# A change to a kernel

A Trainium2 kernel in raw Bass. Each change is traced through the code before it is run; then its result is given, and at the end why.

## The inputs

From the reference program:

~~~python
D_MODEL = 2048
BATCH = 1
SEQ = 256
DEPTH = 1
N_MIXERS = 3
D_FF = 4 * D_MODEL
D_PLE = 256
NORM_EPS = 1e-6
LN_EPS = 1e-5
NEG = -1e30
NSA_HEADS = 16
NSA_KV_HEADS = 4
NSA_HPG = NSA_HEADS // NSA_KV_HEADS
NSA_HEAD_DIM = D_MODEL // NSA_HEADS
NSA_CMP_LEN = 32
NSA_CMP_STRIDE = 16
NSA_CMP_HIDDEN = NSA_HEAD_DIM
NSA_SEL_LEN = 64
NSA_SEL_TOPK = 16
NSA_SEL_LOCAL = 2
NSA_WINDOW = 512
NSA_Q_BLOCK = 32
NSA_FORCE = 1e9
NSA_IN_WIDTH = NSA_HEADS * NSA_HEAD_DIM + 6 * NSA_KV_HEADS * NSA_HEAD_DIM + 3 * NSA_HEADS
CONV_WIDTH = 31
CONV_INNER = D_MODEL
GLA_HEADS = 4
GLA_DK = D_MODEL // 2 // GLA_HEADS
GLA_DV = D_MODEL // GLA_HEADS
GLA_GATE_RANK = 16
GLA_GATE_NORM = 16.0
GLA_CHUNK = 64
GLA_IN_WIDTH = 2 * GLA_HEADS * GLA_DK + 2 * GLA_HEADS * GLA_DV + GLA_GATE_RANK
MIX_WIDTH = D_MODEL
BLOCK = 128
EPS = 1e-6
SWA_HEADS = 16
SWA_KV_HEADS = 2
SWA_HEAD_DIM = 64
SWA_GROUP = SWA_HEADS // SWA_KV_HEADS
WINDOW = 128
REL_BUCKETS = 32
REL_MAX_DIST = 128
MLA_HEADS = 8
def setup_inputs(seed=0):
    out = dict(first_inputs(seed))
    for name, value in second_inputs(seed + 1).items():
        if name != "x":
            out[name + "_2"] = value
    return out
def setup_inputs(seed=0):
    import zlib
    import numpy as np
    out = dict(_drawn_inputs(seed))
    spreads = {}
    factors = {'norm_mix': 8.0,
     'norm_ffn': 3.435,
     'norm_ple': 200.0,
     'norm_final': 2.675,
     'nsa_cmp_pos_k': 8.0,
     'nsa_cmp_pos_v': 8.0,
     'b_mod_2': 3.643,
     'attn_norm_g_2': 8.0,
     'swa_sinks_2': 26.67,
     'rel_bias_2': 3.228,
     'mla_q_norm_g_2': 8.0,
     'mla_kv_norm_g_2': 8.0,
     'mlp_norm_g_2': 6.149,
     'final_norm_g_2': 21.9}
    for name, (base, spread) in spreads.items():
        noise = np.random.default_rng([zlib.crc32(name.encode()), seed]).standard_normal(out[name].shape)
        drawn = base * np.exp(spread * noise) if base else spread * noise
        out[name] = __import__('jax').numpy.asarray(drawn.astype(out[name].dtype))
    for name, factor in factors.items():
        out[name] = (out[name] * factor).astype(out[name].dtype)
    return out
~~~

## The kernel

This version passes the check below. Parts that the changes do not touch are left out, as marked.

~~~python
from contextlib import ExitStack, contextmanager
import concourse.bass as bass
from concourse import mybir
import numpy as np
F32 = mybir.dt.float32
F32R = mybir.dt.float32r
BF16 = mybir.dt.bfloat16
ALU = mybir.AluOpType
ACT = mybir.ActivationFunctionType
AX = mybir.AxisListType
P = 128
S = 256
D = 2048
T = S // P
KC = D // P
BANKS = KC // 2
NW = 512
# ... lines 18 to 22 left out
NSA_HEADS, NSA_G, DH = 16, 4, 128
HPG = NSA_HEADS // NSA_G
CMP_LEN, CMP_STRIDE = 32, 16
N_CMP = (S - CMP_LEN) // CMP_STRIDE + 1
CPAD = 32
SWA_HEADS, SWA_KV, SWA_D, WINDOW, BUCKETS = 16, 2, 64, 128, 32
MLA_HEADS, Q_RANK, KV_RANK, NOPE, ROPE, VD = 8, 384, 128, 128, 64, 128
QK = NOPE + ROPE
GT = 3 * P
SLOTS = 4
RAW = 2048
# ... lines 34 to 38 left out
    def at(self, sem, ahead=0):
        v = self.n.get(sem, 0) + ahead
        return self.reg * self.per[sem] + v if self.reg is not None and self.per.get(sem) else v
    def next(self, sem, k=1):
        self.n[sem] = self.n.get(sem, 0) + k
        return self.at(sem)
@contextmanager
def loop(engine, counts, trips, per):
    before = dict(counts.n)
# ... lines 48 to 55 left out
def program(nc, a):
    with ExitStack() as ctx:
        base = (nc.sbuf_base + 63) // 64 * 64
        cursor = [base]
        def place(name, shape, dt=F32, at=None):
            size = int(np.prod(shape[1:])) * (2 if dt == BF16 else 4)
            where = cursor[0] if at is None else at
            if at is None:
                cursor[0] += (size + 31) // 32 * 32
            assert where + size <= nc.sbuf_usable_end, (name, where + size)
            return nc.alloc_sbuf_tensor_at(name, shape, dt, offset=where)
# ... lines 67 to 70 left out
        raw = place("raw", [P, SLOTS, RAW])
        upper = place("upper", [P, SLOTS, SPLIT], F32R)
        lower = place("lower", [P, SLOTS, SPLIT], F32R)
        xs = place("xs", [P, KC, 2, S], F32R)
        h = place("h", [P, T, D])
        work = area(8192)
        half = place("half", [P, 4, S], at=work)
        summed = place("summed", [P, 4, S], at=work + 4096)
# ... lines 79 to 84 stand in the diff
        U = area(43008)
        modraw = place("modraw", [P, 2, D], at=M)
# ... lines 87 to 89 left out
        blk = place("blk", [P, CMP_LEN, NSA_G, N_CMP], at=G)
        vcmp = place("vcmp", [P, NSA_HEADS, DH], at=G)
        cprob = place("cprob", [P, T, NSA_HEADS, CPAD], at=G + 8192)
        cprobT = place("cprobT", [P, NSA_G, S], at=G + 12288)
        pin = place("pin", [P, 2, 2, S], F32R, at=G)
        hidden = place("hidden", [P, KC, 2, S], F32R, at=U)
        heads = place("heads", [P, 32, S], at=U)
        vtok = place("vtok", [P, 2, T, NW], at=U + 32768)
# ... lines 98 to 117 left out
        gain1 = place("gain1", [P, D], at=G)
        gain2 = place("gain2", [P, D], at=G + 8192)
        toe = [half, summed]
        ident = place("ident", [P, P])
        flip = place("flip", [P, P])
        ones = place("ones", [P, P])
        ident_b = place("ident_b", [P, P], BF16)
        causal_b = place("causal_b", [P, P], BF16)
        vcol = place("vcol", [P, 2 * P + CMP_LEN])
        modcol = place("modcol", [P, 6, KC])
        silu_c = place("silu_c", [P, KC])
        gates = place("gates", [P, T, 3 * NSA_HEADS])
# ... lines 130 to 132 left out
        norm = place("norm", [P, 3, 4])
        affine = place("affine", [P, KC])
        angle = place("angle", [P, 2, T, ROPE // 2])
        sinks = place("sinks", [P, SWA_HEADS])
        eps = place("eps", [P, 1])
# ... lines 138 to 146 stand in the diff
        landed = [sem(f"landed{i}") for i in range(SLOTS)]
        upper_ready, lower_ready, step_used = sem("upper_ready"), sem("lower_ready"), sem("step_used")
        direct_used = sem("direct_used")
        half_copied, evacuated = sem("half_copied"), sem("evacuated")
        squared, hidden_upper, hidden_ready = sem("squared"), sem("hidden_upper"), sem("hidden_ready")
        mod_landed = [sem(f"mod_landed{i}") for i in range(2)]
        mod_added, mod_summed, mod_stored = sem("mod_added"), sem("mod_summed"), sem("mod_stored")
        x_landed = [sem(f"x_landed{i}") for i in range(T)]
        rows_landed, aux_landed, consts = sem("rows_landed"), sem("aux_landed"), sem("consts")
        rows_turned, cols_ready, c_sigmoid, c_ready = sem("rows_turned"), sem("cols_ready"), sem("c_sigmoid"), sem("c_ready")
        bias_placed, bias_sum, bias_table, bias_stored = sem("bias_placed"), sem("bias_sum"), sem("bias_table"), sem("bias_stored")
        h_ready, squares, squares_v, mean_ready = sem("h_ready"), sem("squares"), sem("squares_v"), sem("mean_ready")
        rms_ready, rstd_ready = sem("rms_ready"), sem("rstd_ready")
        scaled_a, scaled_v, turned, x_upper, x_ready = sem("scaled_a"), sem("scaled_v"), sem("turned"), sem("x_upper"), sem("x_ready")
        mod_cols = sem("mod_cols")
# ... lines 162 to 171 stand in the diff
        toe_landed = [sem(f"toe_landed{i}") for i in range(2)]
        sink_gap = sem("sink_gap")
        lat_squares, lat_rms, lat_scaled, lat_turned, lat_upper, lat_ready = sem("lat_squares"), sem("lat_rms"), sem("lat_scaled"), sem("lat_turned"), sem("lat_upper"), sem("lat_ready")
        v_stored = sem("v_stored")
        roped, heads_turned, heads_copied = sem("roped"), sem("heads_turned"), sem("heads_copied")
        act_step, dve_step, pool_step = sem("act_step"), sem("dve_step"), sem("pool_step")
        stored = sem("stored")
        def chunks(w):
            return w.rearrange("(k p) n -> p k n", p=P)
        w_in, w_out = chunks(a["nsa_w_in"][0]), chunks(a["nsa_w_out"][0])
# ... lines 182 to 187 left out
        NSA_Q = NSA_HEADS * DH
        KV_COLS = {"vs": NSA_Q + 3 * NW, "kw": NSA_Q + 4 * NW, "vw": NSA_Q + 5 * NW, "gates": NSA_Q + 6 * NW}
# ... lines 190 to 200 left out
        NSA_JOBS = [("nsa", g, b) for g in range(NSA_G) for b in range(2)]
# ... lines 202 to 204 left out
        def _(sp):
# ... lines 206 to 212 left out
            def unit(src, K, N, frees=(lower_ready, 2)):
                free_slot()
                release.append(frees)
                slot = st["unit"] % SLOTS
                st["unit"] += 1
                dst = raw[:, slot, 0:K * N].rearrange("p (k n) -> p k n", n=N)
                sp.dma_start(dst, src).then_inc(landed[slot], 16)
# ... lines 220 to 229 left out
            def group(w, col, row=0, n=NW, mods=None):
                for j in range(4):
                    k = row + 4 * j
                    rows = bass.ds(k, 4) if not isinstance(row, int) else slice(k, k + 4)
                    cols = bass.ds(col, n) if not isinstance(col, int) else slice(col, col + n)
                    unit(w[:, rows, cols], 4, n)
                    if mods and j >= 2:
                        mod_unit(*mods[j - 2])
# ... lines 238 to 248 left out
            group(w_in, 0, mods=[mods_of(0), mods_of(1)])
            group(w_in, NW, mods=section_rows(2, 0))
# ... lines 251 to 264 stand in the diff
                mod_unit(*rows_cols)
            with loop(sp, c, NG - 1, {lower_ready: 8, mod_added: 2}) as i:
# ... lines 267 to 272 left out
            def quarter_mods(q):
                rows = [slice((8 + j) % KC * P, ((8 + j) % KC + 1) * P) for j in range(KC)]
# ... lines 275 to 301 left out
        def _(pool):
            c = Counts()
            def link(op):
                op.then_inc(pool_step, 1)
                pool.wait_ge(pool_step, c.next(pool_step))
# ... lines 307 to 319 left out
            for m, fill in ((0, NEG), (1, 0.0)):
                nc.gpsimd.affine_select(out=cmask[:, m], in_=cmask[:, m], compare_op=ALU.is_ge, fill=fill,
                                        base=-(CMP_LEN - 1), pattern=[[P, T], [-CMP_STRIDE, N_CMP]],
                                        channel_multiplier=1)
            nc.gpsimd.tensor_copy(ident_b[:], ident[:]).then_inc(consts, 1)
# ... lines 325 to 329 left out
            nc.gpsimd.memset(table[:], NEG).then_inc(bias_placed, 1)
            pool.wait_ge(bias_table, 1)
            pool.dma_start(scratch, table[:]).then_inc(bias_stored, 16)
            pool.wait_ge(bias_stored, 16)
# ... lines 334 to 345 stand in the diff
        def _(act):
            c = Counts()
            st = dict(unit=0, step=0)
            def link(op):
                op.then_inc(act_step, 1)
                act.wait_ge(act_step, c.next(act_step))
            def split(K, N, spec, first):
                k0, nk, n0, nn = spec
                if first:
                    slot = st["unit"] % SLOTS
                    act.wait_ge(landed[slot], c.next(landed[slot], 16))
                    st["unit"] += 1
                slot = (st["unit"] - 1) % SLOTS
                if st["step"] >= SLOTS:
                    act.wait_ge(step_used, c.at("steps", 1 - SLOTS))
# ... lines 361 to 368 left out
            def group(before=(), n=NW, start=0):
                for s in range(start, 8):
                    split(4, n, std_steps(n)[s % 2], s % 2 == 0)
                    if 2 <= s < 2 + len(before):
                        before[s - 2](s + 1)
            def group_summed(ahead):
                act.wait_ge(step_used, c.at("steps", -ahead))
            def none(ahead):
                c.next("groups")
            def copy_half(parity):
                def f(ahead):
                    group_summed(ahead)
                    act.wait_ge(evacuated, c.at("groups"))
                    nc.scalar.activation(half[:], ps[:, 4 * parity:4 * parity + 4, S:2 * S],
                                         ACT.Copy).then_inc(half_copied, 1)
                    c.next("groups")
                return f
# ... lines 386 to 390 left out
                def f(ahead):
                    act.wait_ge(squared, c.next(squared))
                    nc.scalar.activation(hidden[:, 4 * g:4 * g + 4, 0, :], summed[:],
                                         ACT.Copy).then_inc(hidden_upper, 1)
# ... lines 395 to 447 left out
            def all_evacuated():
                act.wait_ge(evacuated, c.at("groups"))
# ... lines 450 to 456 left out
            nc.scalar.activation(silu_c[:], vcol[:, COL["c"]:COL["c"] + KC], ACT.Sigmoid).then_inc(c_sigmoid, 1)
            group([first_half])
# ... lines 459 to 477 stand in the diff
            act.wait_ge(c_turned, 1)
            nc.scalar.activation(cprobT[:].rearrange("p g s -> p (g s)"), ps[:, 5:7, :].rearrange("p b n -> p (b n)"),
                                 ACT.Copy).then_inc(c_prob, 1)
            def job_exps(n, kind, scale):
                act.wait_ge(bias_ready, c.next(bias_ready))
                if kind == "swa":
                    nc.scalar.activation(stat[:, 4, n % 2, :], stat[:, 4, n % 2, :], ACT.Exp)
                for t in range(T):
                    for j in range(HPG):
                        w = P * (t + 1)
                        src = ps[:, 0, P * j:P * j + P] if t == 0 else ps[:, 1 + j // 2, S * (j % 2):S * (j % 2) + S]
# ... lines 489 to 494 left out
            def job_turned(n):
                act.wait_ge(prob_turned, c.next(prob_turned))
                if n >= 2:
                    act.wait_ge(pv_done, c.next(pv_done))
                nc.scalar.activation(probT[:, n % 2, :], ps[:, 3:6, :].rearrange("p b n -> p (b n)"),
                                     ACT.Copy).then_inc(probT_ready, 1)
            def mix_parts(jobs, n, base):
                kind, i, b = jobs[n]
                if kind == "nsa":
                    return (4 * i, 4, ps[:, 6:8, :].rearrange("p b (c s) -> p (b c) s", s=S)) if b else None
                if kind == "swa":
                    return 2 * i, 2, ps[:, 6 + i % 2, :].rearrange("p (c s) -> p c s", s=S)
                return 8 + 4 * i, 4, ps[:, 6:8, :].rearrange("p b (c s) -> p (b c) s", s=S)
            def attention(jobs, base, scale_of):
                for n in range(len(jobs) + 1):
                    if n < len(jobs):
                        job_exps(base + n, jobs[n][0], scale_of(jobs[n][0]))
                    if n >= 1:
                        part = mix_parts(jobs, n - 1, base)
                        if part:
                            k, m, src = part
                            act.wait_ge(pv_done, base + n)
                            nc.scalar.activation(xs[:, k:k + m, 0, :], src, ACT.Copy).then_inc(mix_upper, 1)
                    if n < len(jobs):
                        job_turned(base + n)
            SCALE = {"nsa": DH ** -0.5, "swa": 1.0, "mla": QK ** -0.5}
            attention(NSA_JOBS, 0, SCALE.get)
            def pin_upper(ahead):
                act.wait_ge(p_turned, 1)
                nc.scalar.activation(pin[:, :, 0, :], ps[:, 2, :].rearrange("p (k s) -> p k s", s=S),
                                     ACT.Copy).then_inc(p_upper, 1)
# ... lines 526 to 560 left out
                def f(ahead):
                    group_summed(ahead)
                    act.wait_ge(evacuated, c.at("groups"))
                    b = 4 * (c.n["groups"] % 2)
                    nc.scalar.activation(half[:].rearrange("p (t a) s -> p t (a s)", t=T), ps[:, b:b + 2, :],
                                         ACT.Sigmoid).then_inc(ple_gate, 1)
                    c.next("groups")
# ... lines 568 to 618 left out
        def _(dve):
            c = Counts()
            st = dict(unit=0, step=0, mod=0)
            def link(op):
                op.then_inc(dve_step, 1)
                dve.wait_ge(dve_step, c.next(dve_step))
# ... lines 625 to 657 left out
            def group(before=(), n=NW, mods=None, store=None, at=(3, 6)):
                for s in range(8):
                    split(4, n, std_steps(n)[s % 2], s % 2 == 0)
                    if 2 <= s < 2 + len(before):
                        before[s - 2](s + 1)
                    if s == 3 and store is not None:
                        store_mod(store)
                    if mods is not None and s in at:
                        add_mod(mods + (s == at[1]))
            def group_summed(ahead):
                dve.wait_ge(step_used, c.at("steps", -ahead))
            def done(op):
                op.then_inc(evacuated, 1)
                c.next("groups")
            def own_before():
                if c.n.get("groups", 0):
                    dve.wait_ge(evacuated, c.at("groups"))
            def columns_out(parity, dst):
                def f(ahead):
                    dve.wait_ge(half_copied, c.next(half_copied))
                    done(nc.vector.tensor_tensor(dst, ps[:, 4 * parity:4 * parity + 4, 0:S], half[:], ALU.add))
                return f
            def square(parity):
                def f(ahead):
                    dve.wait_ge(half_copied, c.next(half_copied))
                    done(nc.vector.tensor_tensor(summed[:], ps[:, 4 * parity:4 * parity + 4, 0:S], half[:], ALU.add))
                    own_before()
                    nc.vector.scalar_tensor_tensor(summed[:], summed[:], 0.0, summed[:], ALU.max,
                                                   ALU.mult).then_inc(squared, 1)
                return f
            def lower_hidden(g):
                def f(ahead):
                    dve.wait_ge(hidden_upper, c.next(hidden_upper))
                    nc.vector.tensor_tensor(hidden[:, 4 * g:4 * g + 4, 1, :], summed[:],
                                            hidden[:, 4 * g:4 * g + 4, 0, :], ALU.subtract).then_inc(hidden_ready, 1)
                return f
            def rows_of(parity):
                return ps[:, 4 * parity:4 * parity + 2, :]
# ... lines 696 to 708 left out
            def copy_rows(parity, dst):
                def f(ahead):
                    group_summed(ahead)
                    done(nc.vector.tensor_copy(dst, rows_of(parity)[:, :, 0:dst.shape[-1]]))
                return f
# ... lines 714 to 786 left out
            def nothing(ahead):
                pass
            def bias_table_out(ahead):
                dve.wait_ge(bias_sum, 1)
                dve.wait_ge(bias_placed, 1)
                nc.vector.tensor_copy(table[:, P - 1:2 * P - 1], ps[0:SWA_HEADS, 7, 0:P]).then_inc(bias_table, 1)
            def heads_out(parity, i):
                return columns_out(parity, heads[:, bass.ds(i * 4, 4), :])
            group([heads_out(0, 0)], mods=2)
            per = {"steps": 16, "groups": 2, upper_ready: 16, half_copied: 2, mod_added: 4,
                   mod_landed[0]: 32, mod_landed[1]: 32}
# ... lines 798 to 836 stand in the diff
                op = nc.vector.scalar_tensor_tensor(
                    cprob[:, t, :, 0:N_CMP], ps[:, 7, S * t:S * t + S].rearrange("p (h n) -> p h n", n=16)[:, :, 0:N_CMP],
                    DH ** -0.5, cmask[:, 0, t].unsqueeze(1).to_broadcast([P, NSA_HEADS, N_CMP]), ALU.mult, ALU.add)
            link(op)
# ... lines 841 to 850 stand in the diff
            for t in range(T):
                op = nc.vector.tensor_tensor(cprob[:, t, :, 0:N_CMP], cprob[:, t, :, 0:N_CMP],
                                             cmask[:, 1, t].unsqueeze(1).to_broadcast([P, NSA_HEADS, N_CMP]), ALU.mult)
            link(op)
            nc.vector.tensor_tensor(flat, flat, cstat[:, 2, :].unsqueeze(2).to_broadcast([P, T * NSA_HEADS, N_CMP]),
                                    ALU.mult).then_inc(c_scaled, 1)
            def wide(n):
                return ps[:, 1:3, :].rearrange("p b (h k) -> p (b h) k", k=S)
            def attention(jobs, base):
                for n in range(len(jobs) + 1):
# ... lines 861 to 889 left out
                    if n >= 1:
# ... lines 891 to 894 left out
                        if kind == "swa":
                            k, w, src = 2 * i, 2, ps[:, 6 + i % 2, :].rearrange("p (c s) -> p c s", s=S)
                        else:
                            k, w = (4 * i if kind == "nsa" else 8 + 4 * i), 4
                            src = ps[:, 6:8, :].rearrange("p b (c s) -> p (b c) s", s=S)
# ... lines 900 to 906 stand in the diff
                split_ahead(0, SLOTS - 1)
                pending(SLOTS - 1)
# ... lines 909 to 955 left out
                def f(ahead):
                    sv, hv = half[:].rearrange("p (t a) s -> p t (a s)", t=T), h[:, :, g * NW:(g + 1) * NW]
                    dve.wait_ge(ple_gate, c.next(ple_gate))
                    link(nc.vector.tensor_tensor(sv, sv, embed[:, :, g * NW:(g + 1) * NW], ALU.mult))
                    done(nc.vector.tensor_tensor(hv, sv, hv, ALU.add))
# ... lines 961 to 975 left out
            def scaled_queries(parity, dst):
                def f(ahead):
                    dve.wait_ge(half_copied, c.next(half_copied))
                    done(nc.vector.tensor_tensor(dst, ps[:, 4 * parity:4 * parity + 4, 0:S], half[:], ALU.add))
                    own_before()
                    link(nc.vector.tensor_scalar(dst, dst, SWA_D ** -0.5, None, ALU.mult))
                return f
# ... lines 983 to 988 stand in the diff
                for i, (o, n) in enumerate(((256, Q_RANK), (640, KV_RANK))):
                    link(nc.vector.tensor_tensor_reduce(half[:].rearrange("p a s -> p (a s)")[:, 0:n], tok[:, t, o:o + n],
# ... lines 991 to 1034 left out
            for s in range(2):
# ... lines 1036 to 1038 left out
                dve.wait_ge(evacuated, c.at("groups", 1))
                nc.vector.tensor_copy(vb[:, :, 4 * s:4 * s + 4, :],
                                      ps[:, 4:6, :].rearrange("p t (h d) -> p t h d", d=VD)).then_inc(v_stored, 1)
# ... lines 1042 to 1059 stand in the diff
            last = ffn(gain2, False)
            squares_ahead()
# ... lines 1062 to 1065 left out
        def _(pe):
            c = Counts()
            st = dict(step=0)
            mm = nc.tensor.matmul
# ... lines 1070 to 1082 left out
            def rows(x, par, k, kk, up, low, first, last):
                n = up.shape[-1]
                for t in range(T):
                    out = ps[:, 4 * par + t, 0:n]
                    xu, xl = (x[:, k, j, t * P:(t + 1) * P] for j in range(2))
                    mm(out, xu, up[:, kk, :], start=first, stop=False)
                    mm(out, xu, low[:, kk, :], start=False, stop=False)
                    op = mm(out, xl, up[:, kk, :], start=False, stop=last)
                return op
# ... lines 1092 to 1099 left out
            def group(form, x, n=NW, ready=None, between=None):
                p = st["par"] = (st["par"] + 1) % 2
                bank_free(p)
                for s in range(8):
                    if ready:
                        ready(s)
                    up, low = step(2, n)
                    for kk in range(2):
# ... lines 1108 to 1115 stand in the diff
                b0 = 4 * (1 - p)
                if c.n.get("groups", 0):
                    pe.wait_ge(evacuated, c.at("groups"))
# ... lines 1119 to 1153 left out
            with loop(pe, c, 3, {lower_ready: 16, "groups": 2}):
                group(columns, xs)
                group(columns, xs)
            def sums_and_bias():
# ... lines 1158 to 1204 stand in the diff
                if kind == "swa":
                    pe.wait_ge(toe_landed[i % 2], 16 * (i // 2 + 1))
                for t in range(T):
                    w = P * (t + 1)
                    for j in range(HPG):
                        out = ps[:, 0, P * j:P * j + P] if t == 0 else ps[:, 1 + j // 2, S * (j % 2):S * (j % 2) + S]
                        first = j == 0 if t == 0 else j % 2 == 0
                        hh = HPG * i + j
# ... lines 1213 to 1245 left out
            def mix(n, kind, i, b):
# ... lines 1247 to 1251 left out
                for j in range(HPG):
# ... lines 1253 to 1266 left out
                    op = mm(out[:, P:S], v[1], probT[:, n % 2, 1024 + P * j:1024 + P * j + P], start=False, stop=True,
                            skip_group_check=True)
# ... lines 1269 to 1279 stand in the diff
                mix(base + len(jobs) - 1, *jobs[-1])
            def turn_compressed():
# ... lines 1282 to 1286 left out
                op.then_inc(c_turned, 1)
                pe.wait_ge(c_prob, 1)
            attention(NSA_JOBS, 0, turn_compressed)
            def turn_inputs():
                pe.wait_ge(p_landed, 16)
                for k in range(2):
                    for t in range(T):
                        o = S * k + t * P
                        op = nc.tensor.transpose(ps[:, 2, o:o + P], prow[:, t, k * P:(k + 1) * P], ident[:])
# ... lines 1296 to 1302 stand in the diff
                        group_turned(columns, norms)
                    else:
                        group(columns, xs)
                for g in range(NG):
# ... lines 1307 to 1313 stand in the diff
                    c.next("mods", KC)
                if modulated:
# ... lines 1316 to 1324 left out
            for g in range(NG):
                st["par"] = (st["par"] + 1) % 2
                bank_free(st["par"])
                up, low = step(2, NW)
# ... lines 1329 to 1334 left out
            pe.wait_ge(evacuated, c.at("groups"))
            sum_mod(6 * KC, 0)
# ... lines 1337 to 1344 stand in the diff
                for t in range(T):
                    op = nc.tensor.transpose(ps[:, 4 + k // 2, S * (k % 2) + t * P:S * (k % 2) + (t + 1) * P],
# ... lines 1347 to 1350 left out
            for g in range(3):
                st["par"] = (st["par"] + 1) % 2
                bank_free(st["par"])
                for nk in (2, 1):
                    up, low = step(nk, NW)
# ... lines 1356 to 1403 left out
            op.then_inc(heads_turned, 1)
# ... lines 1405 to 1417 stand in the diff
_INS = ["x", "p", "norm_mix", "norm_ffn", "norm_ple", "norm_final", "ffn_w1", "ffn_w2", "ple_w_proj", "ple_w_gate",
# ... lines 1419 to 1422 left out
def shape_constants():
    half_ = ROPE // 2
# ... lines 1425 to 1448 left out
~~~

## The check

Each version is built for the chip and then run in the instruction-level simulator with its race detector on. The run must end, and the outputs must be finite and agree with the reference within bounds. A version can fail by a data race, a semaphore race, a deadlock, NaN or inf, wrong values, a read of memory that it has not written, or a refusal by the build. The simulator fills memory that was never written with NaN and refuses most reads of bytes that still belong to an earlier tile.

## Change 1, to the kernel above

~~~diff
--- before.py
+++ after.py
@@ -79,6 +79,7 @@
         kcmp = place("kcmp", [P, NSA_G, CPAD], at=work + 4096)
         cstat = place("cstat", [P, 3, T * NSA_HEADS], at=work + 4608)
         hid = place("hid", [P, NSA_G, 7 * CPAD], at=work)
+        gsum = place("gsum", [3 * NSA_HEADS, 2, S], at=work + 5120)
         csig = place("csig", [P, NSA_G, N_CMP], at=work + 3584)
         M = area(24576)
         G = area(16384)
@@ -138,9 +139,11 @@
         COL = dict(mix=0, ffn=16, ple=32, attn=48, mlp=64, c=80, q=96, kv=99, b=P, k=P + 96, v=2 * P)
         onehot = place("onehot", [BUCKETS, P], at=U + 40960)
         relb = place("relb", [BUCKETS, SWA_HEADS], at=U + 41472)
-        table = place("table", [SWA_HEADS, GT], at=G)
+        table = place("table", [SWA_HEADS, GT], at=G + 12288)
         tmp = place("tmp", [P, 2, S], at=work)
         ps = ctx.enter_context(nc.psum_tensor("ps", [P, 8, 512], F32))
+        modrow = place("modrow", [6 * KC, P], at=work + 4096)
+        rows_scratch = nc.dram_tensor("modulation_rows", [6 * KC, P], F32).ap()
         scratch = nc.dram_tensor("bias_by_distance", [SWA_HEADS, GT], F32).ap()
         def sem(name):
             return ctx.enter_context(nc.semaphore(name))
@@ -162,10 +165,10 @@
         gain_landed, p_landed, p_turned, p_upper, p_ready = sem("gain_landed"), sem("p_landed"), sem("p_turned"), sem("p_upper"), sem("p_ready")
         pv_done = sem("pv_done")
         ple_gate = sem("ple_gate")
-        diag_ready, diag_spread, gain_row = sem("diag_ready"), sem("diag_spread"), sem("gain_row")
+        mod_turned, mod_rows, mod_rows_stored, gain_row = sem("mod_turned"), sem("mod_rows"), sem("mod_rows_stored"), sem("gain_row")
         blk_ready, cmp_hidden, cmp_sigmoid, hid_ready = sem("blk_ready"), sem("cmp_hidden"), sem("cmp_sigmoid"), sem("hid_ready")
         cmp_out, cmp_stored = sem("cmp_out"), sem("cmp_stored")
-        gate_logits, gate_ready = sem("gate_logits"), sem("gate_ready")
+        gate_half, gate_sum, gate_turned, gate_ready = sem("gate_half"), sem("gate_sum"), sem("gate_turned"), sem("gate_ready")
         c_scores, c_shifted, c_exp, c_scaled, c_turned, c_prob = sem("c_scores"), sem("c_shifted"), sem("c_exp"), sem("c_scaled"), sem("c_turned"), sem("c_prob")
         scores, bias_ready, exps, prob_ready = sem("scores"), sem("bias_ready"), sem("exps"), sem("prob_ready")
         prob_turned, probT_ready, mixed, mix_upper, mix_ready = sem("prob_turned"), sem("probT_ready"), sem("mixed"), sem("mix_upper"), sem("mix_ready")
@@ -251,14 +254,13 @@
             with loop(sp, c, 5, {lower_ready: 8, mod_added: 2}) as i:
                 group(w_in, i * NW + 2 * NW, mods=section_rows(i * 2 + 4, 0))
             group(w_in, KV_COLS["kw"], mods=[mods_of(14), mods_of(15)])
-            group(w_in, KV_COLS["vs"])
-            group(w_in, KV_COLS["vw"])
-            unit(w_in[:, :, KV_COLS["gates"]:KV_COLS["gates"] + 48], KC, 48, (lower_ready, 1))
-            for name in ("k", "v"):
+            for name, values in (("k", "vs"), ("v", "vw")):
+                group(w_in, KV_COLS[values])
                 w1 = a[f"nsa_cmp_w1_{name}"][0].rearrange("(l p) n -> p l n", p=P)
                 for u in range(2):
                     unit(w1[:, 16 * u:16 * u + 16, :], 16, P, (direct_used, 1))
                 unit(a[f"nsa_cmp_w2_{name}"][0].rearrange("p (k n) -> p k n", k=1), 1, P, (direct_used, 1))
+            unit(w_in[:, :, KV_COLS["gates"]:KV_COLS["gates"] + 48], KC, 48, (lower_ready, 1))
             group(w_out, 0)
             sp.wait_ge(pv_done, len(NSA_JOBS))
             for rows_cols in section_rows(0, 1):
@@ -334,12 +336,19 @@
             pool.dma_start(prow[:], a["p"][0, 0].rearrange("(t p) f -> p t f", p=P)).then_inc(p_landed, 16)
             pool.wait_ge(step_used, STEPS_FFN)
             pool.dma_start(gainrow[:], a["norm_final"].partition_broadcast(P)).then_inc(gain_landed, 16)
+            pool.wait_ge(mod_rows, 1)
+            pool.dma_start(rows_scratch, modrow[:]).then_inc(mod_rows_stored, 16)
+            pool.wait_ge(mod_rows_stored, 16)
             pool.wait_ge(evacuated, GROUPS_UKV)
             for i in range(4):
                 if i >= 2:
                     pool.wait_ge(scores, len(NSA_JOBS) + i - 1)
                 src = bass.AP(scratch.tensor, 4 * i * GT, [[1, P], [GT, 4], [1, 2 * P]])
                 pool.dma_start(toe[i % 2][:], src).then_inc(toe_landed[i % 2], 16)
+            pool.wait_ge(pv_done, len(NSA_JOBS) + 4)
+            for m, gain in ((2, gain1), (5, gain2)):
+                src = bass.AP(rows_scratch.tensor, m * D, [[0, P], [1, D]])
+                pool.dma_start(gain[:], src).then_inc(gain_row, 16)
             pool.wait_ge(step_used, STEPS_FFN2)
             pool.dma_start(gainrow[:], a["final_norm_g_2"].partition_broadcast(P)).then_inc(gain_landed, 16)
         @block.scalar
@@ -459,19 +468,28 @@
             with loop(act, c, 3, {"steps": 16, "groups": 2, **{l: 32 for l in landed}}):
                 group([copy_half(1)])
                 group([copy_half(0)])
-            group([copy_half(1)])
-            group([none])
-            split(KC, 48, (0, KC, 0, 48), True)
-            none(1)
-            none(1)
-            act.wait_ge(gate_logits, 1)
-            nc.scalar.activation(gates[:], gates[:], ACT.Sigmoid).then_inc(gate_ready, 1)
-            for i in range(2):
+            def direct_units():
                 for _ in range(3):
                     c.next(landed[st["unit"] % SLOTS], 16)
                     st["unit"] += 1
-                act.wait_ge(direct_used, 3 * i + 2)
-                nc.scalar.activation(csig[:], ps[:, 3 * i, 0:NSA_G * N_CMP], ACT.Sigmoid).then_inc(cmp_sigmoid, 1)
+            def hidden_sigmoid(i):
+                def f(ahead):
+                    act.wait_ge(direct_used, 3 * i + 2)
+                    nc.scalar.activation(csig[:], ps[:, 2 + i, 0:NSA_G * N_CMP], ACT.Sigmoid).then_inc(cmp_sigmoid, 1)
+                return f
+            group([copy_half(1)])
+            direct_units()
+            group([hidden_sigmoid(0)])
+            direct_units()
+            split(KC, 48, (0, KC, 0, 48), True)
+            for _ in range(3):
+                none(0)
+            hidden_sigmoid(1)(0)
+            group_summed(0)
+            nc.scalar.activation(gsum[:, 0, :], ps[0:48, 0, S:2 * S], ACT.Copy).then_inc(gate_half, 1)
+            act.wait_ge(gate_turned, 1)
+            nc.scalar.activation(gates[:], ps[:, 1, 0:2 * P].rearrange("p (t n) -> p t n", t=T)[:, :, 0:48],
+                                 ACT.Sigmoid).then_inc(gate_ready, 1)
             act.wait_ge(c_shifted, 1)
             cp = cprob[:].rearrange("p t h n -> p (t h) n")[:, :, 0:N_CMP]
             nc.scalar.activation(cp, cp, ACT.Exp).then_inc(c_exp, 1)
@@ -798,39 +816,40 @@
             with loop(dve, c, 3, per) as i:
                 group([heads_out(1, i * 2 + 1)], mods=i * 4 + 4)
                 group([heads_out(0, i * 2 + 2)], mods=i * 4 + 6)
-            group([heads_out(1, 7), nothing, nothing, bias_table_out], store=0)
-            group([copy_rows(0, vtok[:, 0])])
+            def clear(what):
+                def f(ahead):
+                    own_before()
+                    link(nc.vector.memset(what, 0.0))
+                return f
+            def blocks(i, half_):
+                def f(ahead):
+                    src = heads[:, 16 + 4 * i:20 + 4 * i, :].rearrange("p g (m b) -> p g m b", b=CMP_STRIDE)
+                    dst = blk[:, CMP_STRIDE * half_:CMP_STRIDE * (half_ + 1)].rearrange("p l g n -> p g n l")
+                    o = COL["kv"[i]] + CMP_STRIDE * half_
+                    for g in range(NSA_G):
+                        op = nc.vector.tensor_tensor(dst[:, g], src[:, g, half_:half_ + N_CMP],
+                                                     vcol[:, o:o + CMP_STRIDE].unsqueeze(1).to_broadcast([P, N_CMP, CMP_STRIDE]),
+                                                     ALU.add)
+                    if half_:
+                        op.then_inc(blk_ready, 1)
+                return f
+            def hidden_silu(i):
+                def f(ahead):
+                    dve.wait_ge(cmp_sigmoid, i + 1)
+                    nc.vector.tensor_tensor(hid[:, :, 3 * CPAD:3 * CPAD + N_CMP],
+                                            ps[:, 2 + i, 0:NSA_G * N_CMP].rearrange("p (g n) -> p g n", n=N_CMP),
+                                            csig[:], ALU.mult).then_inc(hid_ready, 1)
+                return f
+            def keys_out(ahead):
+                dve.wait_ge(direct_used, 3)
+                nc.vector.tensor_copy(kcmp[:].rearrange("p g n -> p (g n)"), ps[:, 3, 0:P]).then_inc(cmp_stored, 1)
+            group([heads_out(1, 7), clear(hid[:]), clear(cprob[:]), bias_table_out, blocks(0, 0), blocks(0, 1)],
+                  store=0)
+            st["unit"] += 3
+            group([copy_rows(0, vtok[:, 0]), hidden_silu(0), keys_out, blocks(1, 0), blocks(1, 1)])
+            st["unit"] += 3
             split(KC, 48, (0, KC, 0, 48), True)
             copy_rows(1, vtok[:, 1])(1)
-            group_summed(0)
-            done(nc.vector.tensor_copy(gates[:], rows_of(0)[:, :, 0:48]))
-            own_before()
-            nc.vector.tensor_copy(norm[:, 0, 2:3], gates[:, 0, 0:1]).then_inc(gate_logits, 1)
-            dve.wait_ge(bias_stored, 16)
-            nc.vector.memset(hid[:], 0.0)
-            link(nc.vector.memset(cprob[:], 0.0))
-            for i, name in enumerate("kv"):
-                if i:
-                    dve.wait_ge(direct_used, 2)
-                src = heads[:, 16 + 4 * i:20 + 4 * i, :].rearrange("p g (m b) -> p g m b", b=CMP_STRIDE)
-                for half_ in range(CMP_LEN // CMP_STRIDE):
-                    dst = blk[:, CMP_STRIDE * half_:CMP_STRIDE * (half_ + 1)].rearrange("p l g n -> p g n l")
-                    pos = vcol[:, COL[name] + CMP_STRIDE * half_:COL[name] + CMP_STRIDE * (half_ + 1)]
-                    for g in range(NSA_G):
-                        op = nc.vector.tensor_tensor(dst[:, g], src[:, g, half_:half_ + N_CMP],
-                                                     pos.unsqueeze(1).to_broadcast([P, N_CMP, CMP_STRIDE]), ALU.add)
-                op.then_inc(blk_ready, 1)
-                dve.wait_ge(cmp_sigmoid, i + 1)
-                if i:
-                    dve.wait_ge(direct_used, 3)
-                nc.vector.tensor_tensor(hid[:, :, 3 * CPAD:3 * CPAD + N_CMP], ps[:, 3 * i, 0:NSA_G * N_CMP].rearrange("p (g n) -> p g n", n=N_CMP),
-                                        csig[:], ALU.mult).then_inc(hid_ready, 1)
-                dve.wait_ge(direct_used, 3 * i + 3)
-                if i == 0:
-                    nc.vector.tensor_copy(kcmp[:].rearrange("p g n -> p (g n)"), ps[:, 1, 0:P]).then_inc(cmp_stored, 1)
-                else:
-                    nc.vector.tensor_copy(vcmp[:].rearrange("p h n -> p (h n)"),
-                                          ps[:, 3:7, :].rearrange("p b n -> p (b n)")).then_inc(cmp_stored, 1)
             dve.wait_ge(c_scores, 1)
             flat = cprob[:].rearrange("p t h n -> p (t h) n")[:, :, 0:N_CMP]
             for t in range(T):
@@ -841,10 +860,19 @@
             link(nc.vector.tensor_reduce(cstat[:, 0, :], flat, AX.X, ALU.max))
             nc.vector.tensor_tensor(flat, flat, cstat[:, 0, :].unsqueeze(2).to_broadcast([P, T * NSA_HEADS, N_CMP]),
                                     ALU.subtract).then_inc(c_shifted, 1)
+            hidden_silu(1)(0)
+            dve.wait_ge(gate_half, 1)
+            done(nc.vector.tensor_tensor(gsum[:, 1, :], ps[0:48, 0, 0:S], gsum[:, 0, :], ALU.add))
+            own_before()
+            nc.vector.tensor_copy(gsum[:, 0, :], gsum[:, 1, :]).then_inc(gate_sum, 1)
+            dve.wait_ge(direct_used, 6)
+            nc.vector.tensor_copy(vcmp[:].rearrange("p h n -> p (h n)"),
+                                  ps[:, 3:7, :].rearrange("p b n -> p (b n)")).then_inc(cmp_stored, 1)
             dve.wait_ge(c_exp, 1)
             link(nc.vector.tensor_reduce(cstat[:, 1, :], flat, AX.X, ALU.add))
             link(nc.vector.reciprocal(cstat[:, 2, :], cstat[:, 1, :]))
             dve.wait_ge(gate_ready, 1)
+            dve.wait_ge(bias_stored, 16)
             link(nc.vector.tensor_tensor(cstat[:, 2, :].rearrange("p (t h) -> p t h", t=T),
                                          cstat[:, 2, :].rearrange("p (t h) -> p t h", t=T),
                                          gates[:].rearrange("p t (h b) -> p t h b", b=3)[:, :, :, 0], ALU.mult))
@@ -900,7 +928,6 @@
                         nc.vector.tensor_tensor(xs[:, k:k + w, 1, :], src, xs[:, k:k + w, 0, :],
                                                 ALU.subtract).then_inc(mix_ready, 1)
             attention(NSA_JOBS, 0)
-            st["unit"] += 6
             st_par = lambda: c.n["groups"] % 2
             def norm_behind(pending, junk, shift=None, gain_cols=None):
                 squares_ahead(junk)
@@ -983,6 +1010,8 @@
             group([scaled_queries(p0, qa[:, 0:4, :])])
             group([scaled_queries(1 - p0, qa[:, 4:8, :])])
             group([copy_rows(p0, tok[:, :, 0:NW])], n=320)
+            dve.wait_ge(mod_turned, 1)
+            nc.vector.tensor_copy(modrow[:], ps[0:6 * KC, 6, 0:P]).then_inc(mod_rows, 1)
             copy_rows(1 - p0, tok[:, :, NW:832])(0)
             own_before()
             for t in range(T):
@@ -1042,18 +1071,7 @@
                 c.next("groups")
             attention(LATE_JOBS, len(NSA_JOBS))
             st["unit"] += 0
-            def spread_gain(m, dst):
-                for q in range(4):
-                    dg = summed[:].rearrange("p a s -> p (a s)")[:, 0:512].rearrange("p (k n) -> p k n", n=P)
-                    nc.vector.tensor_tensor(dg, ident[:].unsqueeze(1).to_broadcast([P, 4, P]),
-                                            modcol[:, m, 4 * q:4 * q + 4].unsqueeze(2).to_broadcast([P, 4, P]),
-                                            ALU.mult).then_inc(diag_ready, 1)
-                    dve.wait_ge(diag_spread, c.next(diag_spread))
-                    op = nc.vector.tensor_copy(dst[:, q * NW:(q + 1) * NW], ps[:, 7, :])
-                    op.then_inc(gain_row, 1)
-            spread_gain(2, gain1)
-            spread_gain(5, gain2)
-            dve.wait_ge(gain_row, 8)
+            dve.wait_ge(gain_row, 16 * 2)
             shift = (modcol[:, 3, :], modcol[:, 4, :])
             project(gain1, shift=shift, gain_cols=vcol[:, COL["mlp"]:COL["mlp"] + KC])
             to_features(None, shift)
@@ -1108,8 +1126,8 @@
                         k = 2 * s + kk
                         op = form(x, p, k, kk, up, low, k == 0, k == KC - 1)
                     op.then_inc(step_used, 1)
-                    if s == 1 and between:
-                        between()
+                    if between and s in between:
+                        between[s]()
             st["par"] = 1
             def group_turned(form, norms):
                 p = st["par"] = (st["par"] + 1) % 2
@@ -1158,47 +1176,56 @@
                 sum_mod(KC)
                 pe.wait_ge(aux_landed, 16 * 5)
                 mm(ps[0:SWA_HEADS, 7, 0:P], relb[:], onehot[:], start=True, stop=True).then_inc(bias_sum, 1)
-            group(rows, xs, between=sums_and_bias)
-            group(rows, xs)
+            UNITS = [(36, 37, 38), (43, 44, 45)]
+            def raw_weights(u, l):
+                if l == 0:
+                    pe.wait_ge(landed[u % SLOTS], 16 * (u // SLOTS + 1))
+                return raw[:, u % SLOTS, l * P:(l + 1) * P]
+            def hidden_layer(i):
+                pe.wait_ge(blk_ready, i + 1)
+                for l in range(CMP_LEN):
+                    op = mm(ps[:, 2 + i, 0:NSA_G * N_CMP], raw_weights(UNITS[i][l // 16], l % 16),
+                            blk[:, l].rearrange("p g n -> p (g n)"), start=(l == 0), stop=(l == CMP_LEN - 1))
+                    if l % 16 == 15:
+                        op.then_inc(direct_used, 1)
+            def compressed_keys():
+                w = raw_weights(UNITS[0][2], 0)
+                pe.wait_ge(hid_ready, 1)
+                mm(ps[:, 3, 0:P], w, hid[:, :, 3 * CPAD:4 * CPAD], start=True, stop=True).then_inc(direct_used, 1)
+            def compressed_scores():
+                pe.wait_ge(cmp_stored, 1)
+                for t in range(T):
+                    for hh in range(NSA_HEADS):
+                        op = mm(ps[:, 7, S * t + 16 * hh:S * t + 16 * hh + N_CMP], heads[:, hh, t * P:(t + 1) * P],
+                                kcmp[:, hh // HPG, 0:N_CMP], start=True, stop=True)
+                op.then_inc(c_scores, 1)
+            group(rows, xs, between={1: sums_and_bias})
+            hidden_layer(0)
+            group(rows, xs, between={1: compressed_keys, 4: compressed_scores})
+            hidden_layer(1)
             st["par"] = 0
             bank_free(0)
             up, low = step(KC, 48)
             for k in range(KC):
-                op = rows(xs, 0, k, k, up, low, k == 0, k == KC - 1)
+                mm(ps[0:48, 0, :], up[:, k, :], xs[:, k].rearrange("p j s -> p (j s)"), start=(k == 0), stop=False,
+                   skip_group_check=True)
+                op = mm(ps[0:48, 0, 0:S], low[:, k, :], xs[:, k, 0, :], start=False, stop=(k == KC - 1),
+                        skip_group_check=True)
             op.then_inc(step_used, 1)
-            pe.wait_ge(evacuated, c.at("groups"))
-            U0 = 4 * 10 + 1
-            for i in range(2):
-                pe.wait_ge(blk_ready, i + 1)
-                for l in range(CMP_LEN):
-                    u = U0 + 3 * i + l // 16
-                    if l % 16 == 0:
-                        pe.wait_ge(landed[u % SLOTS], 16 * (u // SLOTS + 1))
-                    w = raw[:, u % SLOTS, (l % 16) * P:(l % 16 + 1) * P]
-                    op = mm(ps[:, 3 * i, 0:NSA_G * N_CMP], w, blk[:, l].rearrange("p g n -> p (g n)"),
-                            start=(l == 0), stop=(l == CMP_LEN - 1))
-                    if l % 16 == 15:
-                        op.then_inc(direct_used, 1)
-                u = U0 + 3 * i + 2
-                pe.wait_ge(landed[u % SLOTS], 16 * (u // SLOTS + 1))
-                pe.wait_ge(hid_ready, i + 1)
-                w = raw[:, u % SLOTS, 0:P]
-                if i == 0:
-                    op = mm(ps[:, 1, 0:P], w, hid[:, :, 3 * CPAD:4 * CPAD], start=True, stop=True)
-                    op.then_inc(direct_used, 1)
-                    pe.wait_ge(cmp_stored, 1)
-                    for t in range(T):
-                        for hh in range(NSA_HEADS):
-                            op = mm(ps[:, 7, S * t + 16 * hh:S * t + 16 * hh + N_CMP], heads[:, hh, t * P:(t + 1) * P],
-                                    kcmp[:, hh // HPG, 0:N_CMP], start=True, stop=True)
-                    op.then_inc(c_scores, 1)
-                else:
-                    for g in range(NSA_G):
-                        for j in range(HPG):
-                            op = mm(ps[:, 3 + g, j * DH:(j + 1) * DH], hid[:, g, (3 - j) * CPAD:(7 - j) * CPAD], w,
-                                    start=True, stop=True)
-                    op.then_inc(direct_used, 1)
+            pe.wait_ge(evacuated, c.at("groups", -1))
+            w = raw_weights(UNITS[1][2], 0)
+            pe.wait_ge(hid_ready, 2)
+            for g in range(NSA_G):
+                for j in range(HPG):
+                    op = mm(ps[:, 3 + g, j * DH:(j + 1) * DH], hid[:, g, (3 - j) * CPAD:(7 - j) * CPAD], w,
+                            start=True, stop=True)
+            op.then_inc(direct_used, 1)
+            pe.wait_ge(gate_sum, 1)
+            for t in range(T):
+                op = nc.tensor.transpose(ps[:, 1, P * t:P * t + 48], gsum[:, 0, t * P:(t + 1) * P], ident[0:48, 0:48])
+            op.then_inc(gate_turned, 1)
             pe.wait_ge(cmp_stored, 2)
+            pe.wait_ge(gate_ready, 1)
             def score(n, kind, i, b):
                 if n:
                     pe.wait_ge(exps, n)
@@ -1269,11 +1296,11 @@
                 op.then_inc(pv_done, 1)
             def attention(jobs, base, after_first=None):
                 score(base, *jobs[0])
-                if after_first:
-                    after_first()
                 for n in range(len(jobs)):
                     if n + 1 < len(jobs):
                         score(base + n + 1, *jobs[n + 1])
+                    if n == 0 and after_first:
+                        after_first()
                     if n:
                         mix(base + n - 1, *jobs[n - 1])
                     turn_probs(base + n)
@@ -1296,7 +1323,7 @@
                 op.then_inc(p_turned, 1)
             pe.wait_ge(mix_ready, NSA_G)
             for g in range(NG):
-                group(rows, xs, between=None if g else turn_inputs)
+                group(rows, xs, between=None if g else {1: turn_inputs})
             def quarter(norms, between):
                 for g in range(NG):
                     if g == 0 and norms is not None:
@@ -1307,7 +1334,7 @@
                     def ready(s, g=g):
                         if g == 0 and s in (0, 6):
                             pe.wait_ge(hidden_ready, c.next(hidden_ready, 3 if s == 0 else 1))
-                    group(rows, hidden, ready=ready, between=between if g == 0 else None)
+                    group(rows, hidden, ready=ready, between={1: between} if between and g == 0 else None)
             def ffn(norms, modulated):
                 def between():
                     sum_mod(c.at("mods", 0))
@@ -1337,8 +1364,11 @@
             pe.wait_ge(mod_stored, 6)
             group_turned(columns, 3)
             group(columns, xs)
+            def turn_modulation():
+                op = nc.tensor.transpose(ps[0:6 * KC, 6, 0:P], modcol[:].rearrange("p m k -> p (m k)"), ident[:])
+                op.then_inc(mod_turned, 1)
             group(rows, xs)
-            group(rows, xs, n=320)
+            group(rows, xs, n=320, between={1: turn_modulation})
             pe.wait_ge(evacuated, c.at("groups"))
             pe.wait_ge(lat_scaled, 1)
             for k in range(4):
@@ -1405,13 +1435,6 @@
             pe.wait_ge(heads_copied, 4)
             attention(LATE_JOBS, len(NSA_JOBS))
             pe.wait_ge(mix_ready, NSA_G + len(LATE_JOBS))
-            for q in range(8):
-                pe.wait_ge(diag_ready, q + 1)
-                if q:
-                    pe.wait_ge(gain_row, q)
-                mm(ps[:, 7, :], ones[:], summed[:].rearrange("p a s -> p (a s)")[:, 0:512], start=True,
-                   stop=True).then_inc(diag_spread, 1)
-            pe.wait_ge(gain_row, 8)
             for g in range(NG):
                 group(rows, xs)
             ffn(4, False)
~~~

### Trace

1. The hunks in order.
 - `gsum`, [48, 2, 256] at work+5120.
 - `table` moves to G+12288; `modrow` at work+4096; DRAM `rows_scratch`.
 - Semaphores: diag pair replaced by `mod_turned`, `mod_rows`, `mod_rows_stored`; `gate_logits` replaced by `gate_half`, `gate_sum`, `gate_turned`.
 - SP: unit order becomes vs, w1/w2 k, vw, w1/w2 v, gates.
 - Pool: stores `modrow`, later loads `gain1` and `gain2` by broadcast after `pv_done` 12.
 - ACT: sigmoids of the compression and of the gates move into and behind the groups (banks 0, 1, 2, 3).
 - DVE: clears, block building, `hidden_silu(0)` and key copy become befores of vs and vw; `gsum` sum; `modrow` copy; `spread_gain` removed.
 - PE: `between` becomes a dict; `hidden_layer`, `compressed_keys`, `compressed_scores`; gate matmuls with 48 output partitions in bank 0; transposes into bank 1 and bank 6; in `attention`, `after_first` moves behind the second `score`; the gain spreading goes.

2. Bytes in `work`. `hid` is 4·224·4 = 3584, `csig` 240 at 3584, `kcmp` 512 at 4096, `cstat` 384 at 4608 (ends 4992), `gsum` 2048 at 5120 (ends 7168). No overlap inside the 8192 bytes. `half` shares the first 4096: does `clear(hid)` overwrite it too early? It runs at s=3 after `heads_out(1, 7)` at s=2, with `own_before()` waiting on `evacuated`. Closed.

3. Unit numbers. Eight column groups are units 0–31, vs 32–35, then 36, 37, 38, vw 39–42, then 43, 44, 45, gates 46. This agrees with `UNITS = [(36, 37, 38), (43, 44, 45)]`. Unit 42 takes slot 2 and needs unit 38 released, that is `direct_used` 3, from `compressed_keys` after s=1 of vw. That waits `hid_ready` 1, given by DVE after its split s=3, which uses unit 40 in slot 0, freed by `direct_used` 1. No cycle. Gates in slot 2 need 16·12 = 192 on `landed[2]`; `direct_units()` advances ACT's counts for both triples.

4. The vs and vw phase. `hidden_layer(0)` waits `blk_ready` 1, incremented by `blocks(0, 1)` at s=7 of vs on DVE. ACT at s=2 of vw waits `direct_used` 2, which follows. DVE `hidden_silu(0)` at s=3 waits `cmp_sigmoid` 1; `keys_out` at s=4 waits `direct_used` 3. PE's `compressed_scores` after s=4 waits `cmp_stored` 1. Split s=4 needs vw step 0 used, already issued. Each wait is met. `o = COL["kv"[i]]` gives COL["k"]=224 and COL["v"]=256, and 256+32 = 288 is the width of `vcol`.

5. Overwrites. `blocks(1, 0)` rewrites `blk` after `keys_out` has waited `direct_used` 3, past the reads by `hidden_layer(0)`. `vcmp`, over `blk`, is written after `direct_used` 6, past `hidden_layer(1)` at 5. Bank 3 holds the keys, then hidden layer 1; PE waited `cmp_stored` 1 between. `table` lies under `cprobT`; DVE waits `bias_stored` 16 before `c_scaled`, so the later write of `cprobT` is behind the DMA.

6. Gates. The matmul takes `up[:, k, :]` as stationary with 48 columns and 512 moving columns, one full bank, the limit the Trainium skill gives for one matmul. Columns 0:S add the low part; columns S:2S hold the low half of x. ACT copies the second half, DVE adds it, and the copy to `gsum[:, 0, :]` sits behind `own_before()`. The transpose of [48, 128] with a 48×48 identity yields [128, 48] in bank 1. That bank last held vs, covered by `pe.wait_ge(evacuated, c.at("groups", -1))`. Three `none(0)` match vs, vw and gates. PE then waits `gate_ready` 1 before scores can enter banks 0–2. Closed.

7. Chain after the gates. DVE passes `c_scores`, shifts, increments `c_shifted`, does `hidden_silu(1)(0)` (ACT gives `cmp_sigmoid` 2 after `direct_used` 5), waits `gate_half`, gives `gate_sum`, waits `direct_used` 6, gives `cmp_stored` 2. PE transposes, ACT gives `gate_ready`, then `c_exp`. DVE goes on to `c_scaled`. No cycle so far.

8. The moved `after_first`. PE now runs `score(base, *jobs[0])`, then at n=0 first `score(base + n + 1, *jobs[n + 1])`, then `after_first()`, which is `turn_compressed`. NSA_JOBS has 8 entries, so n+1 = 1 < 8 and `score(1, ...)` is entered. Its opening is `if n: pe.wait_ge(exps, n)`, so PE waits `exps` ≥ 1. Who increments `exps`?

9. ACT's side has no hunk past `c_exp`. Its order is: the Exp that increments `c_exp`, then `act.wait_ge(c_turned, 1)`, the `cprobT` copy, and only later `attention(NSA_JOBS, 0, SCALE.get)`, whose first call is `job_exps(0, ...)`. The increment line of `exps` falls in lines left out of `job_exps`, but the exponentials of job 0 are issued there, after the `c_turned` wait. `c_turned` comes from `op.then_inc(c_turned, 1)` in `turn_compressed` alone.

10. Can anything break the ring? PE at `exps` ≥ 1 waits for ACT's job 0 exponentials; ACT waits `c_turned` ≥ 1; PE issues that only after `score(1)`. Each queue stands at its own wait, and engines meet only through semaphores, so neither gets on. In the earlier order `after_first()` stood between `score(0)` and `score(1)`, so `c_turned` came first. DVE computes `c_scaled` and the bias of job 0 but cannot produce job 0's exponentials. The ring closes on every schedule.

11. Remaining places. `turn_modulation` writes ps[0:96, 6, 0:P] after `mod_stored` 6; the modulation row order m·2048 + k·128 + p matches the `m * D` offset of the broadcast. Pool waits `mod_rows_stored` before `toe` reuses `summed`. `gain_row` reaches 16·2 = 32 for two DMAs and DVE waits for the full 32. Whether G is free once `pv_done` is 12 rests on lines left out. None of this is reached.

12. Weighing. The only fault the printed lines show is the ring between PE's `exps` wait in the second `score` and ACT's `c_turned` wait. It stands early in the first attention and does not depend on timing. Forecast: a deadlock.

Verdict before the run: it deadlocks (chance of passing: 3 in 100).

### Result

The version deadlocked.

~~~text
DeadlockException: Deadlock detected!
simulate(): machine quiescent with 64 timeline(s) still parked — deadlock:
  core 0 I-1403: parked on SemWait { wait: SyncWait { sync_type: semaphore, id: 106, ant_name: Some("step_used"), wait_mode: sem_ge_imm, wait_value: Some(369), wait_reg: None }, receive_overhead_ns: 8 }
  core 0 I-1658: parked on SemWait { wait: SyncWait { sync_type: semaphore, id: 168, ant_name: Some("c_turned"), wait_mode: sem_ge_imm, wait_value: Some(1), wait_reg: None }, receive_overhead_ns: 8 }
  core 0 I-269: parked on SemWait { wait: SyncWait { sync_type: semaphore, id: 148, ant_name: Some("pv_done"), wait_mode: sem_ge_imm, wait_value: Some(8), wait_reg: None }, receive_overhead_ns: 0 }
  core 0 I-3855: parked on SemWait { wait: SyncWait { sync_type: semaphore, id: 172, ant_name: Some("exps"), wait_mode: sem_ge_imm, wait_value: Some(1), wait_reg: None }, receive_overhead_ns: 7 }
[cut]
~~~

## Trying a fix

Steps 8 to 10 found this ring: `exps` at 1 is PE's wait in the second `score`, `c_turned` at 1 is ACT's wait before job 0. The repair must let ACT issue job 0's exponentials first; moving the `cprobT` copy behind them keeps PE's new order.

~~~diff
--- before.py
+++ after.py
@@ -494,7 +494,8 @@
             cp = cprob[:].rearrange("p t h n -> p (t h) n")[:, :, 0:N_CMP]
             nc.scalar.activation(cp, cp, ACT.Exp).then_inc(c_exp, 1)
-            act.wait_ge(c_turned, 1)
-            nc.scalar.activation(cprobT[:].rearrange("p g s -> p (g s)"), ps[:, 5:7, :].rearrange("p b n -> p (b n)"),
-                                 ACT.Copy).then_inc(c_prob, 1)
+            def copy_compressed():
+                act.wait_ge(c_turned, 1)
+                nc.scalar.activation(cprobT[:].rearrange("p g s -> p (g s)"), ps[:, 5:7, :].rearrange("p b n -> p (b n)"),
+                                     ACT.Copy).then_inc(c_prob, 1)
             def job_exps(n, kind, scale):
                 act.wait_ge(bias_ready, c.next(bias_ready))
@@ -524,8 +525,10 @@
                     return 2 * i, 2, ps[:, 6 + i % 2, :].rearrange("p (c s) -> p c s", s=S)
                 return 8 + 4 * i, 4, ps[:, 6:8, :].rearrange("p b (c s) -> p (b c) s", s=S)
-            def attention(jobs, base, scale_of):
+            def attention(jobs, base, scale_of, after_first=None):
                 for n in range(len(jobs) + 1):
                     if n < len(jobs):
                         job_exps(base + n, jobs[n][0], scale_of(jobs[n][0]))
+                    if n == 0 and after_first:
+                        after_first()
                     if n >= 1:
                         part = mix_parts(jobs, n - 1, base)
@@ -537,5 +540,5 @@
                         job_turned(base + n)
             SCALE = {"nsa": DH ** -0.5, "swa": 1.0, "mla": QK ** -0.5}
-            attention(NSA_JOBS, 0, SCALE.get)
+            attention(NSA_JOBS, 0, SCALE.get, copy_compressed)
             def pin_upper(ahead):
                 act.wait_ge(p_turned, 1)
~~~

Job 0's exponentials need only its scores and bias, so `exps` reaches 1, PE passes the second `score` and transposes, and ACT copies banks 5 and 6 before `job_turned(0)`. PE still waits `c_prob` before `turn_probs`. The risk is the left-out placement of the probabilities: if they overlap `cprob`, a race appears. The later modulation rows and gains have not run either. A pass is likely. Chance of passing: 77 in 100.

The patched version passed the check.

The pass confirms that the ring was the only fault the check found; the patched version was not run on a chip. The patch cures it: ACT's `cprobT` copy follows job 0's exponentials, PE keeps its new order, and no part of the change is given up. That the probabilities lie clear of `cprob` rested on left-out lines; the race detector reported nothing. Restoring `after_first()` between the two `score` calls on PE would open the same ring without moving ACT's copy (not run). The "must" before the patch is therefore too strong: it holds only if PE's new order is to stay.

## Why change 1 failed

The deciding rule comes from the code: a wait is never met when its increment sits behind another wait that only the waiter can meet, and only after its own wait. The Trainium skill's page on hangs names unsatisfiable semaphore waits as a cause, so a chip would hang too (not run).

Before the change, `after_first()` stood ahead of the `score` of job 1, so ACT's wait was met before PE asked for the exponentials.

The trace in hindsight. Steps 8 to 10 decided it, and they hold.

The unit numbers (36 to 38, 43 to 45, gates 46 at 192) and the `work` offsets in steps 2 and 3 recount correctly.

Step 9 placed the increment of `exps` in left-out lines of `job_exps`. The parked waits agree with that, and the pass bears it out, because the patch only puts ACT's `c_turned` wait and copy behind `job_exps` of job 0. Step 11 left open whether G is free for the gains; the patched version keeps that Pool load and passes, which settles it for the simulator only.

To carry over. When a callback is moved past a call that waits on another engine, list what that engine must do before it makes the awaited increment, and check that none of it waits for the moved callback.
